# A change to a kernel

A Trainium2 kernel in Tile. Each change is traced through the code before it is run; then its result is given, and at the end why.

## The inputs

From the reference program:

~~~python
D_MODEL = 2048
BATCH = 1
SEQ = 256
DEPTH = 2
N_MIXERS = 2
N_RWKV_LAYERS = (DEPTH + 1) // 2
N_DIFF_LAYERS = DEPTH // 2
NORM_EPS = 1e-6
RWKV_HEAD = 64
RWKV_HEADS = D_MODEL // RWKV_HEAD
RWKV_WIDTH = RWKV_HEADS * RWKV_HEAD
DECAY_LORA = 96
ICLR_LORA = 96
GN_EPS = 64e-5
N_SHIFT_PATHS = 6
DIFF_HEAD = 64
DIFF_HEADS = D_MODEL // (2 * DIFF_HEAD)
DIFF_WIDTH = DIFF_HEADS * 2 * DIFF_HEAD
SUBLN_EPS = 1e-5
Q_BLOCK = 128
kernel_name = "rwkv7_diffattn_interleaved_trunk"
_drawn_inputs = setup_inputs
def setup_inputs(seed: int = 0) -> dict:
    key = jax.random.key(seed)
    ks = jax.random.split(key, 24)
    nr, nd = N_RWKV_LAYERS, N_DIFF_LAYERS
    D = D_MODEL
    n = jax.random.normal
    return {
        "x": n(ks[0], (BATCH, SEQ, D), jnp.float32),
        "norm_w": 1.0 + 0.02 * n(ks[1], (DEPTH, D), jnp.float32),
        "rwkv_mu": jax.random.uniform(ks[2], (nr, N_SHIFT_PATHS, D), jnp.float32),
        "rwkv_w_in": n(ks[3], (nr, D, 4 * RWKV_WIDTH), jnp.float32) * D ** -0.5,
        "rwkv_w0": n(ks[4], (nr, D), jnp.float32) - 1.0,
        "rwkv_w1": n(ks[5], (nr, D, DECAY_LORA), jnp.float32) * D ** -0.5,
        "rwkv_w2": n(ks[6], (nr, DECAY_LORA, D), jnp.float32) * (0.1 * DECAY_LORA ** -0.5),
        "rwkv_a0": 0.1 * n(ks[7], (nr, D), jnp.float32),
        "rwkv_a1": n(ks[8], (nr, D, ICLR_LORA), jnp.float32) * D ** -0.5,
        "rwkv_a2": n(ks[9], (nr, ICLR_LORA, D), jnp.float32) * (0.1 * ICLR_LORA ** -0.5),
        "rwkv_k_k": 0.85 + 0.05 * n(ks[10], (nr, D), jnp.float32),
        "rwkv_k_a": 1.0 + 0.05 * n(ks[11], (nr, D), jnp.float32),
        "rwkv_r_k": 0.1 * n(ks[12], (nr, RWKV_HEADS, RWKV_HEAD), jnp.float32),
        "rwkv_ln_w": 1.0 + 0.02 * n(ks[13], (nr, D), jnp.float32),
        "rwkv_ln_b": 0.01 * n(ks[14], (nr, D), jnp.float32),
        "rwkv_w_out": n(ks[15], (nr, RWKV_WIDTH, D), jnp.float32) * RWKV_WIDTH ** -0.5,
        "diff_w_in": n(ks[16], (nd, D, 4 * DIFF_WIDTH), jnp.float32) * D ** -0.5,
        "diff_lambda": 0.1 * n(ks[17], (nd, 4, DIFF_HEAD), jnp.float32),
        "diff_subln_w": 1.0 + 0.02 * n(ks[18], (nd, 2 * DIFF_HEAD), jnp.float32),
        "diff_w_out": n(ks[19], (nd, DIFF_WIDTH, D), jnp.float32) * DIFF_WIDTH ** -0.5,
        "final_norm_w": 1.0 + 0.02 * n(ks[20], (D,), jnp.float32),
    }
def setup_inputs(seed=0):
    import zlib
    import numpy as np
    out = dict(_drawn_inputs(seed))
    spreads = {}
    factors = {'rwkv_w1': 8.0,
     'rwkv_w2': 8.0,
     'rwkv_k_k': 7.46,
     'rwkv_ln_w': 5.66,
     'rwkv_ln_b': 8.0,
     'diff_lambda': 4.499,
     'diff_subln_w': 8.0,
     'final_norm_w': 2.882}
    for name, (base, spread) in spreads.items():
        noise = np.random.default_rng([zlib.crc32(name.encode()), seed]).standard_normal(out[name].shape)
        drawn = base * np.exp(spread * noise) if base else spread * noise
        out[name] = __import__('jax').numpy.asarray(drawn.astype(out[name].dtype))
    for name, factor in factors.items():
        out[name] = (out[name] * factor).astype(out[name].dtype)
    return out
~~~

## The kernel

This version passes the check below. Parts that the changes do not touch are left out, as marked.

~~~python
import math
from contextlib import ExitStack
import concourse.bass as bass
import concourse.tile as tile
from concourse import mybir
from concourse.masks import make_identity
from concourse._compat import with_exitstack
F32 = mybir.dt.float32
F32R = mybir.dt.float32r
AF = mybir.ActivationFunctionType
ALU = mybir.AluOpType
AX = mybir.AxisListType
P = 128
D = 2048
T = 256
NT = T // P
KT = D // P
C = 64
NCH = T // C
NG = 4
NPG = 4
LORA = 96
DECAY_HALF = 0.5 * math.exp(-0.5)
NORM_EPS = 1e-6
GN_EPS = 64e-5
SUBLN_EPS = 1e-5
# ... lines 27 to 37 stand in the diff
    nc = tc.nc
    base = ctx.enter_context(tc.tile_pool(name="base", bufs=1))
    stage = ExitStack()
    pools = {"cur": stage.enter_context(tc.tile_pool(name="start", bufs=1))}
    psp = ctx.enter_context(tc.tile_pool(name="psp", bufs=1, space=bass.MemoryType.PSUM))
# ... lines 43 to 103 stand in the diff
                    break
    def need(*names):
        while not done.issuperset(names):
            yield 0
    def staggered(gens, ready, lag):
        act, n, wait = [], 0, 0
        while act or n < len(gens):
            if n < len(gens) and wait <= 0 and ready(n):
                act.append(gens[n])
                n, wait = n + 1, lag
# ... lines 114 to 120 stand in the diff
    xin = L([P, NT, D], "xin")
    xr = x[0].rearrange("(t p) d -> p t d", p=P)
    halves = [slice(q * 1024, (q + 1) * 1024) for q in range(2)]
    prm = L([P, P], "prm")
    for q in halves:
        for t in range(NT):
            DMA.dma_start(xin[:, t, q], xr[:, t, q])
    DMA.dma_start(prm[0:32, :], norm_w.rearrange("l (k p) -> (l k) p", p=P))
    DMA.dma_start(prm[32:128, :], mu[0].rearrange("s (k p) -> (s k) p", p=P))
    plan = []
    def rows(w, k0, n, c0):
        plan.extend((w, k0 + i, c0) for i in range(0, n, 2))
    for s in (1, 0, 2, 3):
        for j in range(NG):
            rows(w_in[0], 0, KT, s * D + 512 * j)
# ... lines 136 to 138 left out
    for j in range(NG):
        for s in range(4):
            rows(d_w_in[0], 0, KT, s * D + 512 * j)
# ... lines 142 to 146 left out
    def fetch(i):
        if i < len(plan):
            w, k0, c0 = plan[i]
            raws[i] = S([P, 2, 512], "wraw", RAW)
            DMA.dma_start(raws[i], w[k0 * P:(k0 + 2) * P, c0:c0 + 512].rearrange("(k p) c -> p k c", p=P))
    def high(i):
        if i < len(plan):
            his[i] = S([P, 2, 512], "whi", LEAD + 1, F32R)
            A.copy(his[i], raws[i])
    def low(i):
        if i < len(plan):
            los[i] = S([P, 2, 512], "wlo", LEAD + 1, F32R)
            V.tensor_tensor(los[i], raws[i], his[i].bitcast(F32), op=ALU.subtract)
# ... lines 160 to 162 left out
    DMA.dma_start(prm2[0:16, :], k_k[0].rearrange("(k p) -> k p", p=P))
    DMA.dma_start(prm2[16:32, :], k_a[0].rearrange("(k p) -> k p", p=P))
# ... lines 165 to 181 left out
    def gemm(xs, n, tok, evac, each=None):
        ps = [big_bank(), big_bank()]
        for kp in range(n):
# ... lines 185 to 189 left out
            hi, lo, xk = his.pop(i0), los.pop(i0), xs[kp]
# ... lines 191 to 211 left out
    ident = S([P, P], "ident")
    make_identity(nc, ident)
    eps = S([P, 4], "eps")
# ... lines 215 to 221 left out
        A.activation(r, ss, AF.Sqrt, bias=eps[:, 0:1], scale=1.0 / n)
# ... lines 223 to 238 left out
    for _ in range(20):
# ... lines 240 to 260 left out
    def pair(late=False):
# ... lines 262 to 272 left out
        yield from staggered([mix_pairs(path, kp, xs) for kp in range(KT // 2)], lambda n: True, 1)
    def spill(shape, tag):
        return [dr.tile(shape, F32, name=f"{tag}{j}") for j in range(NG)]
    rd = spill([NPG, P, T], "rd")
    kd_ = spill([NPG, P, T], "kd")
    vdr = spill([T, 512], "vdr")
    yd = spill([T, 512], "yd")
    ard = spill([NPG, P, T], "ard")
    ppd = spill([NPG, P, T], "ppd")
    bkd = spill([NPG, P, 2 * T], "bkd")
    def save_ch(dst, name):
        def evac(ps):
            for i in range(2):
                ev = S([P, 512], "ev", 3)
                A.copy(ev, ps[i])
                store(dst[2 * i:2 * i + 2].rearrange("b p t -> p b t"), ev.rearrange("p (b t) -> p b t", b=2),
                      name if i == 1 else None)
        return evac
    def save_tok(dst, name):
        def evac(ps):
            for t in range(NT):
                ev = S([P, 512], "ev", 3)
                A.copy(ev, ps[t])
                store(dst[t * P:(t + 1) * P], ev, name if t == NT - 1 else None)
        return evac
    tw = S([LORA + 1, T], "tw")
    ta = S([LORA, T], "ta")
    nc.gpsimd.memset(tw[LORA:LORA + 1, :], 1.0)
    def lora():
        for path, wl, dst in ((1, w1s, tw), (4, a1s, ta)):
            ps = I("us")
            for k in range(KT + 4):
                if k < KT:
                    m = L([P, T], "lmx", 8)
                    mix(path, k, m)
                    if k == 0:
                        ms = []
                    ms.append(m)
                if k >= 4:
                    mm(ps[0:LORA, 0:T], wl[:, k - 4, :], ms[k - 4], start=(k == 4), stop=(k == KT + 3))
                if k % 4 == 3:
                    yield 1
            if path == 1:
                A.activation(dst[0:LORA, :], ps[0:LORA, 0:T], AF.Tanh)
            else:
                V.tensor_copy(dst, ps[0:LORA, 0:T])
        next_stage("rwkv")
        top("keys")
        sd_ = L([P, NPG, P], "sd")
        nc.gpsimd.memset(sd_, 0.0)
        state["sd"] = sd_
        done.add("lora")
    state = {}
    def chunks(ap):
        return ap.rearrange("p (c t) -> p c t", c=NCH)
    gs, wss, zfs = [dict() for _ in range(NG)], {}, {}
    def key_loads(j, q):
        b = 4 * j + q
        kb = Y([P, T], "kb", 2)
        DMA.dma_start(kb, kd_[j][q])
        w2s = Y([LORA + 1, P], "w2s", 2)
        DMA.dma_start(w2s[0:LORA, :], w2[0, :, b * P:(b + 1) * P])
        DMA.dma_start(w2s[LORA:LORA + 1, :], w0[0:1, b * P:(b + 1) * P])
        a2s = Y([LORA, P], "a2s", 2)
        DMA.dma_start(a2s, a2[0, :, b * P:(b + 1) * P])
        return kb, w2s, a2s
    def keys():
        yield from need("lora", "k0")
# ... lines 341 to 343 left out
        for j in range(NG):
            if j == 2:
                yield from need("W0")
                yield 0.3
            rns = gs[j]["rns"] = L([P, NPG, NCH], "rns", 4)
            dcy = gs[j]["dcy"] = L([P, NPG, NCH - 1], "dcy", 4)
            if j % 2 == 0:
                wss[j] = L([P, 2, NPG, NCH, C], "ws")
            ws = wss[j - j % 2][:, j % 2]
            for q in range(NPG):
                b = 4 * j + q
                kb, w2s, a2s = nxt
                if q == NPG - 1 and j < NG - 1:
                    yield from need(f"k{j + 1}")
                if b < 4 * NG - 1:
                    nxt = key_loads((b + 1) // 4, (b + 1) % 4)
                tz = I("ka")
                for t in range(NT):
                    mm(tz[:, t * P:(t + 1) * P], tw[:, t * P:(t + 1) * P], w2s, start=True, stop=True)
# ... lines 363 to 369 stand in the diff
                A.activation(ti, tz[:, T:2 * T], AF.Tanh, bias=ha0[:, b:b + 1], scale=0.5)
                yield 1.1
                ln = I("ka")
                for t in range(NT):
                    mm(ln[:, 130 * t:130 * t + 130], th[:, t * P:(t + 1) * P], mtri.rearrange("p h j -> p (h j)"),
                       start=True, stop=True)
                for c in range(NCH):
                    for h in range(2):
                        mm(ln[64 * h:64 * h + 64, 260 + c:261 + c], sq[64 * h:64 * h + 64, c * C:(c + 1) * C],
                           ind[64 * h:64 * h + 64, h:h + 1], start=True, stop=True)
                pp = Y([P, NCH, 65], "pp", 1)
                pi = Y([P, NCH, 65], "th", 2)
                A.activation(pp.rearrange("p c j -> p (c j)"), ln[:, 0:260], AF.Exp, scale=-DECAY_HALF)
                A.activation(pi.rearrange("p c j -> p (c j)"), ln[:, 0:260], AF.Exp, scale=DECAY_HALF)
                bkc = Y([P, NCH, 2, C], "bkc", 1)
                for e, (bias, scale) in enumerate(((hkk, hkk), (oka, hka))):
                    A.activation(bkc[:, :, e, :], chunks(ti), AF.Identity, bias=bias[:, b:b + 1],
                                 scale=scale[:, b:b + 1])
                V.tensor_scalar(rns[:, q], ln[:, 260:260 + NCH], 1e-24, None, op0=ALU.max)
                V.reciprocal(rns[:, q], rns[:, q])
                ar0 = Y([P, T], "ar0", 1)
                V.scalar_tensor_tensor(chunks(ar0), chunks(kb), nkk[:, b:b + 1], pp[:, :, 0:64], op0=ALU.mult,
                                       op1=ALU.mult)
                V.tensor_tensor(chunks(kb), chunks(kb), pi[:, :, 1:65], op=ALU.mult)
                V.tensor_tensor(dcy[:, q, :], pp[:, 0:3, 64], pi[:, 1:4, 0], op=ALU.mult)
                yield -0.8
                for e in range(2):
                    V.tensor_tensor(bkc[:, :, e, :], bkc[:, :, e, :], chunks(kb), op=ALU.mult)
                store(ppd[j][q].rearrange("p (c t) -> p c t", c=NCH), pp[:, :, 1:65])
                store(ard[j][q], ar0)
                store(bkd[j][q], bkc.rearrange("p c e t -> p (c e t)"), f"K{j}" if q == NPG - 1 else None)
                yield 0.8
                gb = I("ka")
                gbv = gb[:, 0:T].rearrange("p (c t) -> p c t", c=NCH)
                for c in range(NCH):
                    for h in range(2):
                        s = slice(64 * h, 64 * h + 64)
                        mm(gbv[s, c, :], bkc[s, c, 0, :], ar0[s, c * C:(c + 1) * C], start=True, stop=True)
                V.tensor_tensor(ws[:, q], gbv, rns[:, q, :].unsqueeze(2).broadcast_to([P, NCH, C]), op=ALU.mult)
            done.add(f"B{j}")
        top("late")
        done.add("keys")
    def inverse(j):
# ... lines 413 to 415 left out
        zf = L([P, n, C], "zf", 2)
        nc.gpsimd.memset(zf, 0.0)
        zp = L([P, 32, 32], "zp")
        nc.gpsimd.memset(zp, 1.0)
        nc.gpsimd.affine_select(out=zp, in_=zp, pattern=[[-1, 32], [1, 32]], compare_op=ALU.is_equal, fill=0.0,
                                base=0, channel_multiplier=0)
        wp = L([P, 32, n], "wp")
        ws = wss[j].rearrange("p g q c t -> p (g q c) t")
        for q in range(4):
            s = slice(32 * q, 32 * q + 32)
            o = 32 * (q % 2)
            V.transpose(out=wp[s], in_=ws[s, :, o:o + 32].rearrange("p c t -> p t c"))
            if q % 2 == 0:
                A.copy(zf[s, :, 32:64], ws[s, :, 32:64])
            yield -1.1 if q < 3 else -0.5
        done.add(f"W{j}")
        for t in range(31, 0, -1):
            tmp = L([P, 256], "itmp", 1)
            tv = tmp[:, 0:(32 - t) * t].rearrange("p (n i) -> p n i", n=32 - t)
            V.tensor_tensor(tv, wp[:, t, 0:t].unsqueeze(1).broadcast_to([P, 32 - t, t]),
                            zp[:, t:32, t:t + 1].broadcast_to([P, 32 - t, t]), op=ALU.mult)
            V.tensor_tensor(zp[:, t:32, 0:t], zp[:, t:32, 0:t], tv, op=ALU.add)
            yield -0.7 if t > 1 else -1.1
        for q in range(4):
            s = slice(32 * q, 32 * q + 32)
            o = 32 * (q % 2)
            V.transpose(out=zf[s, :, o:o + 32].rearrange("p c k -> p k c"), in_=zp[s])
            yield -1.1
        zt = L([P, n, 32], "zp")
        for q in (0, 2):
            s = slice(32 * q, 32 * q + 32)
            V.transpose(out=zt[s], in_=zf[s, :, 0:32])
            yield -1.1 if q == 0 else 0.1
        m1 = L([P, n, 32], "wp")
        for g in range(2):
            b = m * g
            m1p = I("qa")
            for i in range(m):
                for h in range(2):
                    s, d = slice(64 * h, 64 * h + 32), slice(64 * h + 32, 64 * h + 64)
                    mm(m1p[d, i * 32:i * 32 + 32], zf[s, b + i, 32:64], zt[s, b + i, :], start=True, stop=True)
            for p0 in (32, 96):
                A.copy(m1[p0:p0 + 32, b:b + m], m1p[p0:p0 + 32].rearrange("p (c t) -> p c t", c=m))
            yield 0.1
            zps = I("qa")
            for i in range(m):
                for h in range(2):
                    s, d = slice(64 * h, 64 * h + 32), slice(64 * h + 32, 64 * h + 64)
                    mm(zps[s, i * 32:i * 32 + 32], m1[d, b + i, :], zf[d, b + i, 32:64], start=True, stop=True)
            for p0 in (0, 64):
                A.copy(zf[p0:p0 + 32, b:b + m, 32:64], zps[p0:p0 + 32].rearrange("p (c t) -> p c t", c=m))
            yield 0.1
        zfs[j] = zfs[j + 1] = zf
        done.add(f"I{j}")
# ... lines 470 to 527 stand in the diff
        def load_v(n):
            if n < N:
                uvs[n] = Y([P, NPG, 2, C], "uv3") if n % 3 == 2 else L([P, NPG, 2, C], ("uv1", "uv2")[n % 3])
                DMA.dma_start(uvs[n][64:128].rearrange("p q h n -> p (q h n)"),
# ... lines 532 to 538 stand in the diff
            g, c = gs[n // NCH], n % NCH
# ... lines 540 to 553 stand in the diff
                accs[n] = I("ka").rearrange("p (q h n) -> p q h n", q=NPG, h=2)
                for q in range(NPG):
                    for h in range(2):
                        from_values(n, q, h)
# ... lines 558 to 564 stand in the diff
            A.copy(xs[64:128], xyv[0:64, :, 1, :])
            if c == NCH - 1:
                done.add(f"C{j}")
# ... lines 568 to 574 stand in the diff
                for h in range(2):
                    s = slice(64 * h, 64 * h + 64)
                    mm(usv[s, q, :], zf[s, z0 + q * NCH + c, :], xs[s, q, :], start=True, stop=True)
            for h in range(2):
# ... lines 579 to 592 stand in the diff
                    if c == 0:
                        V.tensor_tensor(sd[s, :, s], dsv[s], dbc, op=ALU.mult)
                    else:
                        V.tensor_tensor(sd[s, :, s], dsv[s], sd[s, :, s], op=ALU.add)
                        V.tensor_tensor(sd[s, :, s], sd[s, :, s], dbc, op=ALU.mult)
            ahead = n + 1 < N and ready(n + 1)
            if ahead:
                accs[n + 1] = I("ka").rearrange("p (q h n) -> p q h n", q=NPG, h=2)
            for q in range(NPG):
                for h in range(2):
                    halves_(xyv, g, uv, c, q, h, False, 1)
                    if ahead:
                        from_values(n + 1, q, h)
            ye = uv[64:128].rearrange("p q h n -> p (q h n)")
            A.copy(ye, xyv[64:128].rearrange("p q h n -> p (q h n)"))
            store(yd[j][c * C:(c + 1) * C], ye, f"S{j}" if c == NCH - 1 else None)
            yield 1
    ys = {}
    def bc_heads(ap, n=8):
        return ap.unsqueeze(2).broadcast_to([P, n, 512 // n])
    def gated(j):
        for t in range(NT):
            gt = ys["pw"][:, j, t]
            th = S([P, 512], "ev", 3)
            A.activation(th, gt, AF.Tanh, scale=0.5)
            yield 1
            V.scalar_tensor_tensor(gt, th, 1.0, gt, op0=ALU.add, op1=ALU.mult)
        done.add(f"g{j}")
    def gate(j):
        def evac(ps):
            if j == 0:
                ys["pw"] = S([P, NG, NT, 512], "big")
            for t in range(NT):
# ... lines 626 to 682 stand in the diff
            yield from need(f"P{j}")
            yield 1
            for kp in range(2):
                yield from need(f"g3.{2 * j + kp}")
                ps = I("ka")
                for i in range(2):
                    for t in range(NT):
                        transpose(out=ps[:, i * T + t * P:i * T + (t + 1) * P],
                                     in_=ys["pw"][:, j, t, (2 * kp + i) * P:(2 * kp + i + 1) * P], identity=ident)
                xk = pair()
                psv = ps.rearrange("p (i t) -> p i t", i=2)
                A.activation(xk[:, 0], psv, AF.Copy, scale=0.5)
                V.scalar_tensor_tensor(xk[:, 1], psv, 0.5, xk[:, 0].bitcast(F32), op0=ALU.mult, op1=ALU.subtract)
                yts[j // 2].append(xk)
                yield 1
            done.add(f"T{j}")
    xs = {p: [] for p in (0, 2, 3, 5)}
    def first_pairs(kp):
        flip(kp)
        yield 1
        yield from mix_pairs(2, kp, xs[2])
    def beginning():
        yield from staggered([first_pairs(kp) for kp in range(KT // 2)], lambda n: True, 1)
        start(lora(), 1)
    first = beginning()
    next(first)
    low(0)
    next(first)
    next(first)
    for i in range(1, LEAD):
        high(i)
        low(i)
        if i + 1 < LEAD:
# ... lines 716 to 721 stand in the diff
    kkc = par[:, 128:144]
    rkc = par[:, 160:176]
    nkk, hkk, hka, oka, ha0 = (der[:, 16 * i:16 * i + 16] for i in range(5))
    subw = der[:, 80:81]
    def tables():
        nc.gpsimd.memset(ind, 0.0)
        nc.gpsimd.memset(ind[0:64, 0:1], 1.0)
        nc.gpsimd.memset(ind[64:128, 1:2], 1.0)
        nc.gpsimd.memset(mask, 1.0)
        for h in range(2):
            for i, op in ((0, ALU.is_gt), (1, ALU.is_ge)):
                m = mask[64 * h:64 * h + 64, i, :]
                nc.gpsimd.affine_select(out=m, in_=m, pattern=[[1, C]], compare_op=op, fill=0.0, base=0,
                                        channel_multiplier=-1)
        nc.gpsimd.memset(mtri, 0.0)
        for h in range(2):
            m = mtri[64 * h:64 * h + 64, h, :]
            nc.gpsimd.memset(m, 1.0)
            nc.gpsimd.affine_select(out=m, in_=m, pattern=[[1, 65]], compare_op=ALU.is_ge, fill=0.0, base=-1,
                                    channel_multiplier=-1)
        for _ in range(8):
            yield 1
        for h in range(2):
            m = mtri[64 * h:64 * h + 32, h, :]
            V.tensor_scalar(m, m, -1.0, None, op0=ALU.add)
# ... lines 747 to 752 stand in the diff
        V.tensor_scalar(oka, par[:, 144:160], -0.5, 1.0, op0=ALU.mult, op1=ALU.add)
        V.tensor_scalar(ha0, par[:, 176:192], 0.5, None, op0=ALU.mult)
        V.tensor_scalar(subw, par[:, 192:193], 0.5 * (1.0 - LAMBDA_INIT), None, op0=ALU.mult)
    start(first, 0)
    start(tables(), 1)
    for rank, s in ((0, scans), (2, queries), (3, keys), (4, inverses), (5, posts), (1, turns)):
        start(s(), rank)
    n = KT // 2
    for name, path, nxt in (("k", 2, 0), ("r", 0, 3), ("v", 3, 5), ("g", 5, None)):
        for j in range(NG):
            if j == NG - 1 and nxt is not None:
                start(mixer(nxt, xs[nxt]), 1)
            evac = {"k": lambda: save_ch(kd_[j], f"k{j}"), "r": lambda: save_ch(rd[j], f"r{j}"),
                    "v": lambda: save_tok(vdr[j], f"v{j}"), "g": lambda: gate(j)}[name]()
            gemm(xs[path], n, name in "vg", evac, lambda kp: done.add(f"{name}{j}.{kp}"))
    ss1 = S([P, NT, 4], "ss1")
    acc, xt = [], []
    def turn(cb):
        for t in range(NT):
            sq = L([P, 512], "psq", 1)
            A.activation(sq, acc[cb][:, t], AF.Square, accum_out=ss1[:, t, cb:cb + 1])
        yield 1
        for kp in range(2):
            tp = I("ka")
            for i in range(2):
                k = 2 * kp + i
                for t in range(NT):
                    transpose(out=tp[:, i * T + t * P:i * T + (t + 1) * P],
                                 in_=acc[cb][:, t, k * P:(k + 1) * P], identity=ident)
            xk = pair(cb >= 2)
            for i in range(2):
                k = 4 * cb + 2 * kp + i
                A.activation(xk[:, 0, i], tp[:, i * T:(i + 1) * T], AF.Copy, scale=par[:, 16 + k:17 + k])
            for i in range(2):
                k = 4 * cb + 2 * kp + i
                V.scalar_tensor_tensor(xk[:, 1, i], tp[:, i * T:(i + 1) * T], par[:, 16 + k:17 + k],
                                       xk[:, 0, i].bitcast(F32), op0=ALU.mult, op1=ALU.subtract)
            xt.append(xk)
            yield 1
        done.add(f"X{cb}")
# ... lines 793 to 813 left out
        V.tensor_reduce(tot, ss, axis=AX.X, op=ALU.add)
# ... lines 815 to 821 left out
        V.tensor_scalar(rsh, rs1, 0.5, None, op0=ALU.mult)
# ... lines 823 to 849 left out
        V.tensor_reduce(ls, lv, axis=AX.X, op=ALU.add)
# ... lines 851 to 855 left out
    def head(j, h, d):
# ... lines 857 to 872 left out
        for t, (b0, b1) in enumerate(segs):
            for m in range(2):
                A.activation(sc[:, m, b0:b1], sc[:, m, b0:b1], AF.Exp, bias=mx[:, t, m:m + 1],
                             accum_out=sm[:, t, m:m + 1])
# ... lines 877 to 882 left out
        at = L([P, 384], "at", 2)
# ... lines 884 to 887 left out
        tp = I("xy")
# ... lines 889 to 906 left out
        yield from staggered([head(j, h, d) for h in range(4)], lambda h: True, 2)
        A.activation(ssq, ssq, AF.Sqrt, bias=eps[:, 2:3], scale=1.0 / 128)
        V.reciprocal(ssq, ssq)
        V.tensor_tensor(ssq, ssq, i0, op=ALU.mult)
# ... lines 911 to 935 left out
    for j in range(NG):
        d = {}
        def scaled(e):
            def evac(ps):
                dst = d["qk"[e]] = L([P, 4, T], ("qt", "kt2")[e], 2)
# ... lines 941 to 1012 left out
def kernel(**inputs):
# ... lines 1014 to 1019 left out
    arrays, args = {}, []
    for name in _INS:
        a = _np.ascontiguousarray(inputs[name])
        arrays[f"in_{name}_dram"] = a
        args.append(nc.dram_tensor(f"in_{name}_dram", a.shape, _mybir.dt.from_np(a.dtype), kind="ExternalInput").ap())
    for i, (shape, dtype) in enumerate(_OUTS):
        dt = _mybir.dt.from_np(_np.dtype(dtype))
        args.append(nc.dram_tensor(f"out_{i}_dram", shape, dt, kind="ExternalOutput").ap())
# ... lines 1028 to 1032 left out
~~~

## The check

Each version is built for the chip and then run in the instruction-level simulator with its race detector on. The run must end, and the outputs must be finite and agree with the reference within bounds. A version can fail by a data race, a semaphore race, a deadlock, NaN or inf, wrong values, a read of memory that it has not written, or a refusal by the build. The simulator fills memory that was never written with NaN and refuses most reads of bytes that still belong to an earlier tile. Tile gives a tile its slot at its first write; tiles of one tag take their slots in the order in which the code first writes them, while other ready work may be reordered; a deadlock over slots is found when the kernel is built.

## Change 1, to the kernel above

~~~diff
--- before.py
+++ after.py
@@ -27,11 +27,12 @@
 LAMBDA_INIT = 0.8 - 0.6 * math.exp(-0.3 * 1)
 N_DIFF_HEADS = 16
 MASKED = 1e30
+SLACK = 1.0
 BANKS = {"gm": 2, "ka": 2, "qa": 2, "xy": 1, "us": 1}
 LEAD = 3
 RAW = 4
 NR = 6
-LIMITS = (9, 9, 3, 4, 2.5, 3)
+LIMITS = (8, 8, 6, 5, 4, 7)
 @with_exitstack
 def rwkv_diff_trunk(ctx, tc, x, norm_w, mu, w_in, w0, w1, w2, a0, a1, a2, k_k, k_a, r_k, ln_w, ln_b,
                     w_out, d_w_in, d_lam, d_subw, d_w_out, fin_w, out):
@@ -43,61 +44,151 @@
     dr = ctx.enter_context(tc.tile_pool(name="dr", bufs=1, space=bass.MemoryType.DRAM))
     ctx.enter_context(tc.manual_schedule())
     uid = [0]
+    slots, turns_, rows_ = {}, {}, {}
+    def place(tile_, ring, bufs):
+        n = turns_[ring] = turns_.get(ring, -1) + 1
+        slots[tile_.name] = (ring, n % bufs)
+        rows_[tile_.name] = math.prod(tile_.shape[1:])
+        return tile_
     def S(shape, tag, bufs=1, dt=F32):
         uid[0] += 1
-        return base.tile(shape, dt, name=f"{tag}_{uid[0]}", tag=tag, bufs=bufs)
+        return place(base.tile(shape, dt, name=f"{tag}_{uid[0]}", tag=tag, bufs=bufs), "S" + tag, bufs)
     def L(shape, tag, bufs=1, dt=F32):
         uid[0] += 1
-        return pools["cur"].tile(shape, dt, name=f"{tag}_{uid[0]}", tag=tag, bufs=bufs)
+        return place(pools["cur"].tile(shape, dt, name=f"{tag}_{uid[0]}", tag=tag, bufs=bufs), "L" + tag, bufs)
     over = ExitStack()
     def top(name):
         over.close()
         pools["top"] = over.enter_context(tc.tile_pool(name=name, bufs=1))
     def Y(shape, tag, bufs=1, dt=F32):
         uid[0] += 1
-        return pools["top"].tile(shape, dt, name=f"{tag}_{uid[0]}", tag=tag, bufs=bufs)
+        return place(pools["top"].tile(shape, dt, name=f"{tag}_{uid[0]}", tag=tag, bufs=bufs), "Y" + tag, bufs)
     def next_stage(name):
         over.close()
         stage.close()
         pools["cur"] = stage.enter_context(tc.tile_pool(name=name, bufs=1))
     def I(tag):
         uid[0] += 1
-        return psp.tile([P, 512], F32, name=f"{tag}_{uid[0]}", tag=tag, bufs=BANKS[tag])
-    PE, DMA = nc.tensor, nc.sync
-    A = nc.scalar
-    clock = {"pe": 0.0, "dve": 0.0}
-    class Vector:
+        return place(psp.tile([P, 512], F32, name=f"{tag}_{uid[0]}", tag=tag, bufs=BANKS[tag]), tag, BANKS[tag])
+    PE = nc.tensor
+    free = {"pe": 0.0, "dve": 0.0, "act": 0.0, "sp": 0.0, "dma": 0.0}
+    wrote, seen, late = {}, {}, [0.0]
+    def part(ap):
+        dims = list(ap.ap)
+        if str(ap.space).endswith(bass.MemoryType.DRAM):
+            return ap.name, (0, 1, ap.offset, ap.offset + 1 + sum((n - 1) * st for st, n in dims), None)
+        row = rows_[ap.name]
+        lo, p0 = ap.offset % row, ap.offset // row
+        at = {lo}
+        if math.prod(n for st, n in dims[1:]) <= 32:
+            for st, n in dims[1:]:
+                at = {o + i * st for o in at for i in range(n)}
+        else:
+            at = None
+        return slots[ap.name], (p0, p0 + dims[0][1], lo, lo + 1 + sum((n - 1) * st for st, n in dims[1:]), at)
+    def meets(a, b):
+        return (a[0] < b[1] and b[0] < a[1] and a[2] < b[3] and b[2] < a[3]
+                and (a[4] is None or b[4] is None or bool(a[4] & b[4])))
+    def covers(a, b):
+        return (a[0] <= b[0] and a[1] >= b[1] and a[2] <= b[2] and a[3] >= b[3]
+                and (a[4] is None or b[4] is not None and a[4] >= b[4]))
+    def after(table, k, box, eng, t):
+        for other, by, end in table.get(k, ()):
+            if by != eng and meets(box, other):
+                t = max(t, end + 0.07)
+        return t
+    def given(eng, cost, outs, ins):
+        t = free["sp" if eng == "dma" else eng]
+        outs, ins = [part(a) for a in outs] , [part(a) for a in ins]
+        for k, box in ins:
+            t = after(wrote, k, box, eng, t)
+        for k, box in outs:
+            t = after(seen, k, box, eng, after(wrote, k, box, eng, t))
+        if eng == "dma":
+            free["sp"] = t + 0.35
+            n = outs[0][1] if outs[0][1][1] > 1 else ins[0][1]
+            t = max(free["sp"] + 1.6, free["dma"])
+            cost = (n[1] - n[0]) * (n[3] - n[2]) * 4 / 240e3
+        end = t + cost
+        free[eng] = end
+        for k, box in outs:
+            wrote[k] = [w for w in wrote.get(k, ()) if not covers(box, w[0])] + [(box, eng, end)]
+            seen[k] = [r for r in seen.get(k, ()) if not covers(box, r[0])]
+        for k, box in ins:
+            seen[k] = [r for r in seen.get(k, ()) if not (r[1] == eng and covers(box, r[0]))] + [(box, eng, end)]
+        if eng != "pe":
+            late[0] = max(late[0], end)
+    class Engine:
+        def __init__(self, ns, eng, base, rate):
+            self.ns, self.eng, self.base, self.rate = ns, eng, base, rate
         def __getattr__(self, op):
-            fn = getattr(nc.vector, op)
+            fn = getattr(self.ns, op)
             def issue(*args, **kw):
                 dst = args[0] if args else kw["out"]
-                src = [a for a in args[1:3] if hasattr(a, "shape")] + ([kw["in_"]] if "in_" in kw else [])
+                rest = list(args[1:]) + [v for k, v in kw.items() if k not in ("out", "accum_out")]
+                src = [a for a in rest if hasattr(a, "shape")]
                 n = max(math.prod(a.shape[1:]) for a in [dst] + src)
-                clock["dve"] = max(clock["dve"], clock["pe"]) + 0.09 + n * 0.00104
+                cost = self.base + n * self.rate
+                if op == "scalar_tensor_tensor":
+                    cost += 0.06
+                if op == "transpose":
+                    cost = 2.03
+                if "accum_out" in kw:
+                    cost += 0.19
+                given(self.eng, cost, [dst] + ([kw["accum_out"]] if "accum_out" in kw else []), src)
                 return fn(*args, **kw)
             return issue
-    V = Vector()
+    V = Engine(nc.vector, "dve", 0.155, 0.00104)
+    A = Engine(nc.scalar, "act", 0.2, 0.00082)
+    class Queue:
+        def dma_start(self, dst, src):
+            given("dma", 0.0, [dst], [src])
+            nc.sync.dma_start(dst, src)
+    DMA = Queue()
     def mm(out, lhsT, rhs, start, stop, **kw):
-        n = math.prod(rhs.shape[1:]) * (1.0 if rhs.dtype == F32R else 4.0) / 2400
-        clock["pe"] += max(0.055, n)
+        n = math.prod(rhs.shape[1:])
+        if rhs.dtype == F32R:
+            cost = 0.231 * n / 512 if n > 256 else 0.118
+        else:
+            big_ = lhsT.shape[0] * math.prod(lhsT.shape[1:])
+            cost = 0.042 if big_ <= 1024 else 0.075 if big_ <= 8192 and n <= 64 else max(0.43 * n / 256, 0.21 if big_ > 8192 else 0.166)
+        given("pe", cost, [out], [lhsT, rhs])
         PE.matmul(out, lhsT, rhs, start=start, stop=stop, **kw)
     def transpose(out, in_, identity):
-        clock["pe"] += 0.215
+        given("pe", 0.109, [out], [in_])
         PE.transpose(out=out, in_=in_, identity=identity)
     live, done, stores = [], set(), []
     def store(dst, src, name=None):
         stores.append((dst, src, name))
     def start(gen, rank):
-        live.append([rank, gen, 1])
+        live.append([rank, gen, 1, 0.0])
         live.sort(key=lambda s: s[0])
-    def pump(free=False):
+    class Ask(float):
+        def __new__(cls, price, *banks):
+            a = float.__new__(cls, price)
+            a.banks = banks
+            return a
+    def bank_free(tag, n):
+        k = turns_.get(tag, -1) + 1 + n
+        return max([0.0] + [end for _, by, end in seen.get((tag, k % BANKS[tag]), ()) if by != "pe"])
+    def timely(s):
+        if s[2] < 0:
+            return True
+        t = s[3]
+        banks = getattr(s[2], "banks", ())
+        for i, tag in enumerate(banks):
+            t = max(t, bank_free(tag, banks[:i].count(tag)))
+        return t <= free["pe"] + SLACK
+    def pump(any_=False):
         for dst, src, name in stores:
             DMA.dma_start(dst, src)
             done.add(name or "")
         stores.clear()
         for s in list(live):
-            while free or max(0.0, clock["dve"] - clock["pe"]) + abs(s[2]) <= LIMITS[s[0]]:
+            while any_ or (timely(s) and max(0.0, free["dve"] - free["pe"]) + abs(s[2]) <= LIMITS[s[0]]):
+                late[0] = 0.0
                 s[2] = next(s[1], None)
+                s[3] = late[0]
                 if s[2] is None:
                     live.remove(s)
                 if s[2] is None or s[2] >= 0:
@@ -114,7 +205,8 @@
             wait -= 1
             price = [next(a, None) for a in act]
             act = [a for a, c in zip(act, price) if c is not None]
-            yield sum(c for c in price if c is not None)
+            asked = [c for c in price if c is not None]
+            yield Ask(sum(asked), *[b for c in asked for b in getattr(c, "banks", ())])
     def until(*names):
         while not done.issuperset(names):
             pump(True)
@@ -363,7 +455,7 @@
                 mm(tz[:, T:2 * T], a2s, ta, start=True, stop=True)
                 th = Y([P, 260], "th", 2)[:, 0:T]
                 A.activation(th, tz[:, 0:T], AF.Tanh, scale=0.5)
-                V.tensor_scalar(th, th, 1.0, None, op0=ALU.add)
+                A.activation(th, th, AF.Identity, bias=eps[:, 3:4])
                 sq = Y([P, T], "sq", 1)
                 A.activation(sq, kb, AF.Square, scale=kkc[:, b:b + 1])
                 ti = Y([P, T], "ti", 1)
@@ -470,58 +562,59 @@
     def inverses():
         for j in (0, 2):
             yield from inverse(j)
-    def query(j, q):
-        g, b = gs[j], 4 * j + q
-        if q == 0:
+    def query(j, c):
+        g, n = gs[j], j * NCH + c
+        if c == 0:
             g["G"], g["cont"] = [], []
             g["bon"] = L([P, NT, NPG, 2], "bon", 4)
-        rt = L([P, T], "rt", 1)
-        DMA.dma_start(rt, rd[j][q])
-        ppr = L([P, T], "ppr", 1)
-        DMA.dma_start(ppr, ppd[j][q])
-        bkc = L([P, NCH, 2, C], "bkq", 2)
-        DMA.dma_start(bkc.rearrange("p c e t -> p (c e t)"), bkd[j][q])
-        slot = b % NR
-        place, tag, n = (Y, "cont2", NR - 5) if slot > 4 else (S, "acc", 4) if slot else (L, "cont", 1)
-        cont = place([P, 2, NCH, P], tag, n)
-        ar = cont[:, 0].rearrange("p c (a t) -> p c a t", a=2)
-        DMA.dma_start(ar[:, :, 0, :], ard[j][q].rearrange("p (c t) -> p c t", c=NCH))
+        cs = slice(c * C, (c + 1) * C)
+        rt = L([P, NPG, C], "rt", 1)
+        DMA.dma_start(rt, rd[j][:, :, cs].rearrange("q p t -> p q t"))
+        ppr = L([P, NPG, C], "ppr", 1)
+        DMA.dma_start(ppr, ppd[j][:, :, cs].rearrange("q p t -> p q t"))
+        bkc = L([P, NPG, 2, C], "bkq", 2)
+        DMA.dma_start(bkc.rearrange("p q e t -> p q (e t)"),
+                      bkd[j][:, :, c * P:(c + 1) * P].rearrange("q p t -> p q t"))
+        slot = n % NR
+        where, tag, k = (Y, "cont2", NR - 5) if slot > 4 else (S, "acc", 4) if slot else (L, "cont", 1)
+        cont = where([P, 2, NPG, P], tag, k)
+        ar = cont[:, 0].rearrange("p q (a t) -> p q a t", a=2)
+        DMA.dma_start(ar[:, :, 0, :], ard[j][:, :, cs].rearrange("q p t -> p q t"))
         yield 0.8
-        V.tensor_tensor(ar[:, :, 1, :], chunks(rt), chunks(ppr), op=ALU.mult)
-        pr = L([P, T], "pr", 1)
-        V.scalar_tensor_tensor(chunks(pr), ar[:, :, 1, :], rkc[:, b:b + 1], bkc[:, :, 1, :], op0=ALU.mult,
-                               op1=ALU.mult)
-        yield 1.3
-        gm_ = Y([P, 2, NCH, P], "G2", NR - 5) if b % NR > 4 else L([P, 2, NCH, P], "G", 5)
+        V.tensor_tensor(ar[:, :, 1, :], rt, ppr, op=ALU.mult)
+        pr = L([P, NPG, C], "pr", 1)
+        V.tensor_tensor(pr, ar[:, :, 1, :], bkc[:, :, 1, :], op=ALU.mult)
+        yield Ask(1.5, "qa", "qa")
+        gm_ = Y([P, 2, NPG, P], "G2", NR - 5) if n % NR > 4 else L([P, 2, NPG, P], "G", 5)
         gps = [I("qa"), I("qa")]
-        for c in range(NCH):
+        for q in range(NPG):
             for h in range(2):
                 s = slice(64 * h, 64 * h + 64)
-                mm(gps[h][:, c * P:(c + 1) * P], bkc[s, c].rearrange("p e t -> p (e t)"), cont[s, 0, c],
+                mm(gps[h][:, q * P:(q + 1) * P], bkc[s, q].rearrange("p e t -> p (e t)"), cont[s, 0, q],
                    start=True, stop=True)
         for h in range(2):
-            V.tensor_tensor(gm_[:, h], gps[h].rearrange("p (c t) -> p c t", c=NCH),
-                            mask.rearrange("p a t -> p (a t)").unsqueeze(1).broadcast_to([P, NCH, P]),
+            V.tensor_tensor(gm_[:, h], gps[h].rearrange("p (q t) -> p q t", q=NPG),
+                            mask.rearrange("p a t -> p (a t)").unsqueeze(1).broadcast_to([P, NPG, P]),
                             op=ALU.mult)
-        yield 0.2
+        yield Ask(0.2, "qa", "qa")
         tp = I("qa")
-        for c in range(NCH):
-            transpose(out=tp[:, c * P:(c + 1) * P], in_=bkc[:, c].rearrange("p e t -> p (e t)"), identity=ident)
-        A.copy(cont[:, 1].rearrange("p c t -> p (c t)"), tp)
+        for q in range(NPG):
+            transpose(out=tp[:, q * P:(q + 1) * P], in_=bkc[:, q].rearrange("p e t -> p (e t)"), identity=ident)
+        A.copy(cont[:, 1].rearrange("p q t -> p (q t)"), tp)
         bps = I("qa")
-        for t in range(NT):
-            mm(bps[:, 2 * t:2 * t + 2], pr[:, t * P:(t + 1) * P], ind, start=True, stop=True)
-        V.tensor_copy(g["bon"][:, :, q, :], bps[:, 0:2 * NT].rearrange("p (t h) -> p t h", t=NT))
+        s = slice(64 * (c % 2), 64 * (c % 2) + 64)
+        for q in range(NPG):
+            mm(bps[s, 2 * q:2 * q + 2], pr[:, q], indk[:, NPG * j + q, :], start=True, stop=True)
+        V.tensor_copy(g["bon"][s, c // 2], bps[s, 0:2 * NPG].rearrange("p (q h) -> p q h", h=2))
         g["G"].append(gm_)
         g["cont"].append(cont)
-        if q == NPG - 1:
-            done.add(f"Q{j}")
+        done.add(f"q{n}")
     def queries():
         yield from need("lora")
-        def ready(b):
-            return done.issuperset({f"r{b // 4}", f"K{b // 4}"} | ({f"C{(b - NR) // 4}"} if b >= NR else set())
-                                   | ({"keys"} if b == 5 else set()))
-        yield from staggered([query(b // 4, b % 4) for b in range(4 * NG)], ready, 2)
+        def ready(n):
+            return done.issuperset({f"r{n // NCH}", f"K{n // NCH}"} | ({f"c{n - NR}"} if n >= NR else set())
+                                   | ({"keys"} if n == 5 else set()))
+        yield from staggered([query(n // NCH, n % NCH) for n in range(NCH * NG)], ready, 2)
     def scans():
         N = NCH * NG
         uvs, accs = {}, {}
@@ -532,7 +625,7 @@
                               vdr[n // NCH][(n % NCH) * C:(n % NCH + 1) * C])
         def halves_(xyv, g, uv, c, q, h, values, e):
             s = slice(64, 128) if values else slice(0, 64)
-            mm(xyv[64 * e:64 * e + 64, q, h, :], g["G"][q][s, h, c, 64 * e:64 * e + 64], uv[s, q, h, :],
+            mm(xyv[64 * e:64 * e + 64, q, h, :], g["G"][c][s, h, q, 64 * e:64 * e + 64], uv[s, q, h, :],
                start=values and q == 0 and h == 0,
                stop=(not values or (c == 0 and e == 0)) and q == NPG - 1 and h == 1, skip_group_check=not values and c > 0)
         def from_values(n, q, h):
@@ -540,14 +633,14 @@
             for e in range(2):
                 halves_(accs[n], g, uvs[n], c, q, h, True, e)
         def ready(n):
-            return done.issuperset({f"v{n // NCH}", f"Q{n // NCH}"})
+            return done.issuperset({f"v{n // NCH}", f"q{n}"})
         yield from need("v0", "keys")
         load_v(0)
         yield 1
         yield 1
         for n in range(N):
             j, c = n // NCH, n % NCH
-            yield from need(f"v{j}", f"Q{j}", f"I{j - j % 2}")
+            yield from need(f"v{j}", f"q{n}", f"I{j - j % 2}")
             sd, g, uv = state["sd"], gs[j], uvs[n]
             zf, z0 = zfs[j], (j % 2) * NPG * NCH
             if n not in accs:
@@ -558,7 +651,7 @@
             xyv = accs.pop(n)
             if c > 0:
                 for q in range(NPG):
-                    mm(xyv[:, q].rearrange("p h n -> p (h n)"), g["cont"][q][:, 0, c], sd[:, q, :], start=False,
+                    mm(xyv[:, q].rearrange("p h n -> p (h n)"), g["cont"][c][:, 0, q], sd[:, q, :], start=False,
                        stop=q == NPG - 1)
             xs = L([P, NPG, C], "xsc", 1)
             A.copy(xs[0:64], xyv[0:64, :, 0, :])
@@ -568,7 +661,7 @@
             if n + 1 < N:
                 yield from need(f"v{(n + 1) // NCH}")
             load_v(n + 1)
-            yield 1
+            yield Ask(1, "us")
             us = I("us")
             usv = us[:, 0:256].rearrange("p (q n) -> p q n", q=NPG)
             for q in range(NPG):
@@ -579,14 +672,15 @@
                 s = slice(64 * h, 64 * h + 64)
                 V.tensor_tensor(uv[0:64, :, h, :], usv[s], g["rns"][s, :, c:c + 1].broadcast_to([64, NPG, C]),
                                 op=ALU.mult)
-            yield 1
+            yield Ask(1, "xy", "ka")
+            done.add(f"c{n}")
             if c < NCH - 1:
                 ds_ = I("xy")
                 dsv = ds_[:, 0:256].rearrange("p (q n) -> p q n", q=NPG)
                 for q in range(NPG):
                     for h in range(2):
                         s = slice(64 * h, 64 * h + 64)
-                        mm(dsv[s, q, :], g["cont"][q][:, 1, c, s], uv[:, q, h, :], start=True, stop=True)
+                        mm(dsv[s, q, :], g["cont"][c][:, 1, q, s], uv[:, q, h, :], start=True, stop=True)
                 for h in range(2):
                     s = slice(64 * h, 64 * h + 64)
                     dbc = g["dcy"][s, :, c:c + 1].broadcast_to([64, NPG, C])
@@ -626,57 +720,64 @@
                 A.copy(ys["pw"][:, j, t], ps[t])
             start(gated(j), 1)
         return evac
+    def post(j, room):
+        yg, vg = room["y"][j % 2], room["v"][j % 2]
+        DMA.dma_start(yg, yd[j].rearrange("(t p) c -> p t c", p=P))
+        DMA.dma_start(vg, vdr[j].rearrange("(t p) c -> p t c", p=P))
+        yield 1.6
+        mn = L([P, NT, 8], "mn", 2)
+        vr = L([P, NT, 8], "vr", 2)
+        def heads(ap):
+            return ap.rearrange("p (h n) -> p h n", h=8)
+        for t in range(NT):
+            y = yg[:, t]
+            V.tensor_reduce(mn[:, t], heads(y), axis=AX.X, op=ALU.add)
+            V.tensor_scalar(mn[:, t], mn[:, t], 1.0 / 64, None, op0=ALU.mult)
+            V.tensor_tensor(heads(y), heads(y), bc_heads(mn[:, t]), op=ALU.subtract)
+            yield 1.6 if t == 0 else 0.7
+        sqs = []
+        for t in range(NT):
+            sqs.append(room["q"][:, t])
+            A.activation(sqs[t], yg[:, t], AF.Square)
+            v = vg[:, t]
+            V.tensor_tensor(heads(v), heads(v), bc_heads(gs[j]["bon"][:, t].rearrange("p q h -> p (q h)")),
+                            op=ALU.mult)
+            if t == 0:
+                yield 1.4
+            else:
+                V.tensor_reduce(vr[:, 0], heads(sqs[0]), axis=AX.X, op=ALU.add)
+        yield from need(*([f"P{j - 1}"] if j else []))
+        lnwb = L([P, 2, 512], "wp")
+        for i, w in enumerate((ln_w, ln_b)):
+            DMA.dma_start(lnwb[:, i], w[0:1, 512 * j:512 * j + 512].broadcast_to([P, 512]))
+        yield 0.7
+        V.tensor_reduce(vr[:, 1], heads(sqs[1]), axis=AX.X, op=ALU.add)
+        yield 1.4
+        A.activation(vr, vr, AF.Sqrt, bias=eps[:, 1:2], scale=1.0 / 64)
+        for t in range(NT):
+            V.tensor_tensor(vg[:, t], vg[:, t], lnwb[:, 1], op=ALU.add)
+        yield 1.6
+        V.reciprocal(vr, vr)
+        for t in range(NT):
+            y = yg[:, t]
+            V.tensor_tensor(heads(y), heads(y), bc_heads(vr[:, t]), op=ALU.mult)
+            V.tensor_tensor(y, y, lnwb[:, 0], op=ALU.mult)
+            yield 1.4
+        yield from need(f"g{j}")
+        for t in range(NT):
+            y, gt = yg[:, t], ys["pw"][:, j, t]
+            V.tensor_tensor(y, y, vg[:, t], op=ALU.add)
+            V.tensor_tensor(gt, y, gt, op=ALU.mult)
+            if t == 0:
+                yield 1.4
+        done.add(f"P{j}")
     def posts():
-        yield from need("I2")
-        for j in range(NG):
-            yield from need(f"S{j}")
-            lnwb = L([P, 2, 512], "wp")
-            for i, w in enumerate((ln_w, ln_b)):
-                DMA.dma_start(lnwb[:, i], w[0:1, 512 * j:512 * j + 512].broadcast_to([P, 512]))
-            yg = L([P, NT, 512], "ws")
-            DMA.dma_start(yg, yd[j].rearrange("(t p) c -> p t c", p=P))
-            vg = L([P, NT, 512], "zp")
-            DMA.dma_start(vg, vdr[j].rearrange("(t p) c -> p t c", p=P))
-            yield 0
-            yield 1.3
-            mn = L([P, NT, 8], "mn", 1)
-            vr = L([P, NT, 8], "vr", 1)
-            def heads(ap):
-                return ap.rearrange("p (h n) -> p h n", h=8)
-            sqs = []
-            for t in range(NT):
-                y = yg[:, t]
-                V.tensor_reduce(mn[:, t], heads(y), axis=AX.X, op=ALU.add)
-                V.tensor_scalar(mn[:, t], mn[:, t], 1.0 / 64, None, op0=ALU.mult)
-                V.tensor_tensor(heads(y), heads(y), bc_heads(mn[:, t]), op=ALU.subtract)
-                sqs.append(S([P, 512], "ev", 3))
-                A.activation(sqs[t], y, AF.Square)
-                yield 1.3
-            for t in range(NT):
-                v = vg[:, t]
-                V.tensor_tensor(heads(v), heads(v), bc_heads(gs[j]["bon"][:, t].rearrange("p q h -> p (q h)")),
-                                op=ALU.mult)
-                V.tensor_reduce(vr[:, t], heads(sqs[t]), axis=AX.X, op=ALU.add)
-                if t == NT - 1:
-                    A.activation(vr, vr, AF.Sqrt, bias=eps[:, 1:2], scale=1.0 / 64)
-                yield 1.3
-            for t in range(NT):
-                V.tensor_tensor(vg[:, t], vg[:, t], lnwb[:, 1], op=ALU.add)
-            yield 1.3
-            V.reciprocal(vr, vr)
-            for t in range(NT):
-                y = yg[:, t]
-                V.tensor_tensor(heads(y), heads(y), bc_heads(vr[:, t]), op=ALU.mult)
-                V.tensor_tensor(y, y, lnwb[:, 0], op=ALU.mult)
-                yield 1.3
-            yield from need(f"g{j}")
-            for t in range(NT):
-                y, gt = yg[:, t], ys["pw"][:, j, t]
-                V.tensor_tensor(y, y, vg[:, t], op=ALU.add)
-                V.tensor_tensor(gt, y, gt, op=ALU.mult)
-                if t == 0:
-                    yield 1.3
-            done.add(f"P{j}")
+        yield from need("I2", "S0")
+        a, b = L([P, 2, NT, 512], "ws"), L([P, 2, NT, 512], "zf", 2)
+        room = {"y": (a[:, 0], b[:, 0]), "v": (L([P, NT, 512], "zp"), b[:, 1]), "q": a[:, 1]}
+        def ready(j):
+            return done.issuperset({f"S{j}"} | ({f"P{j - 2}"} if j > 1 else set()))
+        yield from staggered([post(j, room) for j in range(NG)], ready, 1)
     yts = [[], []]
     def turns():
         for j in range(NG):
@@ -716,6 +817,7 @@
             fetch(RAW - 1 + i)
         next(first)
     ind = S([P, 2], "ind")
+    indk = S([P, KT, 2], "indk")
     mask = S([P, 2, C], "mask")
     mtri = S([P, 2, 65], "mtri")
     der = S([P, 16 * 5 + 1], "der")
@@ -747,6 +849,7 @@
         pps = I("xy")
         transpose(out=pps[:, 0:65], in_=prm2, identity=ident[0:65, 0:65])
         V.tensor_copy(par[:, 128:193], pps[:, 0:65])
+        V.tensor_tensor(indk, ind.unsqueeze(1).broadcast_to([P, KT, 2]), rkc.unsqueeze(2).broadcast_to([P, KT, 2]), op=ALU.mult)
         V.tensor_scalar(nkk, kkc, -1.0, None, op0=ALU.mult)
         V.tensor_scalar(hkk, kkc, 0.5, None, op0=ALU.mult)
         V.tensor_scalar(hka, par[:, 144:160], 0.5, None, op0=ALU.mult)
~~~

### Trace

1. Inventory in diff order.
 - Constants: `SLACK` is added and `LIMITS` gets new values (six entries, ranks 0 to 5).
 - Helpers: `place` records a ring slot per tile; `given`, `part` and `Engine` replace the old clock; `A` and `DMA` become wrappers; `Ask`, `timely` and `bank_free` gate `pump`.
 - `staggered` yields an `Ask`.
 - keys: the `+1.0` on `th` moves from V to A, with `bias=eps[:, 3:4]`.
 - `query`: one chunk c with four head pairs, instead of one pair with four chunks; tags rt, ppr, bkq, cont/acc/cont2, pr, G/G2 and bon; banks qa.
 - scans: indices swapped to `g["G"][c]` and `g["cont"][c]`; new names `q{n}` and `c{n}`.
 - posts: up to two groups in flight over hand-shared tiles in ws, zf and zp; mn and vr go to 2 slots.
 - New tile `indk` [P,16,2], written in `tables`.

2. Wrappers. `issue` still ends in `return fn(*args, **kw)`, and `Queue.dma_start` forwards to `nc.sync`, so engines and operands stay. With `manual_schedule`, only the emission order moves. `rows_[ap.name]` needs every SBUF or PSUM operand to come from S, L, Y or I; all printed allocations do, DRAM tiles leave `part` early, and `big_bank` is among the left-out lines. `Ask` overrides only `__new__`, so the extra arguments do not upset `float`. The old local `place` in `query` is now `where`, which avoids shadowing the helper.

3. Can `timely` starve a stream? It needs `t <= free["pe"] + SLACK`. Where `until` waits for something, it calls `pump(True)`, and `any_` skips the test. Order changes, but no step is lost.

4. `A.activation(th, th, AF.Identity, bias=eps[:, 3:4])`. The value must be 1.0. `eps = S([P, 4], "eps")` already has four columns, and printed code uses 0, 1 and 2; the fill stands in left-out lines. That a fourth column exists suggests it is filled, but nothing printed gives its value. This stays a residual risk. The Trainium skill describes a bias read as a [128,1] pointer operand, so the form is legal.

5. Query shapes. `rd[j]` is [4,128,256]; `[:, :, cs]` rearranged is [128,4,64], equal to `rt`. `bkd[j]` was stored as `p (c e t)`, so columns c*128 to c*128+127 are e,t of chunk c, equal to `bkc` [128,4,2,64]. `ppd` and `ard` slice the same way. `cont` is [P,2,4,128], 1024 floats as before. Consumers: `g["G"][c][s, h, q, ...]` fits `gm_` [P,2,NPG,P]; `g["cont"][c][:, 0, q]` and `[:, 1, q, s]` fit as well. Lists are appended in the order n, since `staggered` starts queries in order and each has the same steps.

6. The bonus. Formerly `pr` held the factor `rkc[:, b:b+1]`; now `indk[:, NPG*j+q, :]` holds ind times `rkc` column 4j+q. `rkc` is 16 columns, KT is 16, so the broadcasts agree. `bps[s, 2q:2q+2]` has M=64 at partition 64*(c%2), and the copy goes to `bon[s, c // 2]`: token c*64+i sits at partition 64*(c%2)+i of t=c//2. For c=3 that is t=1, partitions 64 to 127. Each matmul has start and stop, so clearing the bits between q's harms no sum. Who writes `indk` first? `tables` does, after about eight yields; the queries need `lora`, `r0` and `K0`, which come through long GEMM work and keys, itself a reader of later `tables` outputs. Closed.

7. Query slots under lag 2. Query n runs in rounds r to r+3, n+1 from r+2. `rt` of n is read at r+1 and rewritten at r+2. `pr` of n is read at r+3; n+1 writes `pr` at r+3 too, but `act` order puts n first. `bkq` has two slots; n+2 loads at r+4, after n's transposes at r+3.

8. Reuse of cont and G. Query n (≥6) needs `c{n - 6}`. `done.add(f"c{n}")` stands before the reads of `g["cont"][c][:, 1, q, s]` and the last `halves_` reads. Can query n+6 get in between? No yield lies between the add and the final `yield 1`, so those reads are emitted first. Rings: n%6 in 1..4 use the four acc slots, n%6 in 0..4 the five G slots; thus n=7 falls on the slots of n=1, n=6 on those of n=0, and n=15 on those of n=9. n=5 waits for `keys`, after `top("late")`. Scans also start from `keys`, and scan 0 needs only `q0`, so there is no circle.

9. Banks. `ahead` needs `q{n+1}`, so `g["G"]` is filled for `from_values`. `accs[n+1]` and `xyv` occupy both ka slots only within one step; other printed ka users write and read theirs inside one step. The qa pairs are also read in the step that writes them. The Trainium skill makes two engines on one bank and quadrant an error, and Tile orders such accesses.

10. Posts, sizes. `a` [P,2,2,512] is 2048 floats, equal to ws [P,2,4,4,64]; `b` fits zf (32·64), and `[P,NT,512]` fits zp. All are requested after `I2` and `S0`. `b` is the third zf tile and takes the slot of zf 0, read by scans 0 to 7; its first write is in post 1, after `S1`. Closed by `ready`'s `f"S{j}"`.

11. Posts, shared q room. `a[:, 1]` serves all posts. Post 0 in round 5 writes `sqs[1]` and reduces `sqs[0]`; post 1, one round behind, then writes `sqs[0]`. In round 6 post 0 reduces `sqs[1]` before post 1 writes it. Post 1 parks at `need(P0)` with `sqs[1]` unread: can post 2 overwrite it? Post 2 starts only after `P0`; post 1 stands earlier in `act`, passes `need` in the very round of `P0`, and reduces one round later, before post 2's fourth step. Posts 2 and 3 repeat this with `P1`.

12. Other post buffers. y and v alternate by j%2, and post j waits for `P{j-2}`. `lnwb` in wp is requested after `P{j-1}`, when its former reads are emitted. mn and vr have two slots for two posts. The arithmetic is unchanged: mean, variance over 64, `y*rstd*w + (v*bon + b)`, gate. Stores mark `S{j}` only after the DMA is emitted.

13. Names. `q{n}` and `c{n}` clash with no printed name; the later stage is partly left out. Space grows by roughly 128 bytes for indk and 128 for mn and vr.

14. Weighing. No printed line yields a certain fault. The riskiest new access is the shared `room["q"]`, closed by the act order of `staggered` together with `ready`'s `f"P{j - 2}"`. Unseen remains the value of `eps` column 3. The forecast is that the version should pass.

Verdict before the run: it passes the check (chance of passing: 80 in 100).

### Result

The version passed the check.

## Why change 1 passed

A near version failed with a data race:

~~~text
PsumBankConflict: PSUM bank conflict (core 0): PE WRITE(ka_745_4349) and the earlier PE WRITE(ka_745_4349) both use PSUM bank 3, partitions 0-31, and nothing orders them: the earlier instruction is PE instruction #2439 and engine PE is only synchronized with PE instructions through #2402. PSUM collision: two Tensor Engine matmuls from different row tiles (stationary operands at SBUF partitions 0 and 64, tiling mode 64x128) write the same PSUM bank quadrant (partitions 0-127 and 0-127) without ordering. The PE array runs different row tiles of one tiling mode concurrently; on trn2 this is NRT error 1004 (PSUM_COLLISION) at 4 or more fp32 columns per matmul and silently wrong sums at 1-2 colum [cut]
~~~

From that version to this one:

~~~diff
--- before.py
+++ after.py
@@ -33,5 +33,5 @@
 RAW = 4
 NR = 6
-LIMITS = (8, 8, 6, 5, 5, 6)
+LIMITS = (8, 8, 6, 5, 4, 7)
 @with_exitstack
 def rwkv_diff_trunk(ctx, tc, x, norm_w, mu, w_in, w0, w1, w2, a0, a1, a2, k_k, k_a, r_k, ln_w, ln_b,
@@ -411,5 +411,7 @@
         next_stage("rwkv")
         top("keys")
-        state["sd"] = L([P, NPG, C], "sd")
+        sd_ = L([P, NPG, P], "sd")
+        nc.gpsimd.memset(sd_, 0.0)
+        state["sd"] = sd_
         done.add("lora")
     state = {}
@@ -650,8 +652,6 @@
             if c > 0:
                 for q in range(NPG):
-                    for h in range(2):
-                        s = slice(64 * h, 64 * h + 64)
-                        mm(xyv[:, q, h, :], g["cont"][c][s, 0, q], sd[s, q, :], start=False,
-                           stop=q == NPG - 1 and h == 1)
+                    mm(xyv[:, q].rearrange("p h n -> p (h n)"), g["cont"][c][:, 0, q], sd[:, q, :], start=False,
+                       stop=q == NPG - 1)
             xs = L([P, NPG, C], "xsc", 1)
             A.copy(xs[0:64], xyv[0:64, :, 0, :])
@@ -682,7 +682,12 @@
                         s = slice(64 * h, 64 * h + 64)
                         mm(dsv[s, q, :], g["cont"][c][:, 1, q, s], uv[:, q, h, :], start=True, stop=True)
-                if c > 0:
-                    V.tensor_tensor(sd, dsv, sd, op=ALU.add)
-                V.tensor_tensor(sd, sd if c > 0 else dsv, g["dcy"][:, :, c:c + 1].broadcast_to([P, NPG, C]), op=ALU.mult)
+                for h in range(2):
+                    s = slice(64 * h, 64 * h + 64)
+                    dbc = g["dcy"][s, :, c:c + 1].broadcast_to([64, NPG, C])
+                    if c == 0:
+                        V.tensor_tensor(sd[s, :, s], dsv[s], dbc, op=ALU.mult)
+                    else:
+                        V.tensor_tensor(sd[s, :, s], dsv[s], sd[s, :, s], op=ALU.add)
+                        V.tensor_tensor(sd[s, :, s], sd[s, :, s], dbc, op=ALU.mult)
             ahead = n + 1 < N and ready(n + 1)
             if ahead:
~~~

The riskiest place is the state term of the scan, which change 1 re-indexes to `g["cont"][c][:, 0, q]`. It accumulates into a `ka` bank, and Tile gives two TensorE writes queue order only. The deciding rule is in the Trainium skill's PSUM page and in the message: different row tiles must not write one bank and quadrant at the same time, and matmul order does not prevent it.

The near version ran, per q, `mm(xyv[:, q, h, :], g["cont"][c][s, 0, q], sd[s, q, :], start=False, ...)` for both h. The stationary operand is [64,128], at partitions 0 and 64, and all 128 output partitions lie in one bank. That fits the message's mode 64x128 and partitions 0-127; the pair is likely the h=0 and h=1 matmuls, since the message names no source lines. Disjoint columns do not help.

This version issues one matmul per q, with K=128 from partition 0, so there is one row tile. It stays correct because `nc.gpsimd.memset(sd_, 0.0)` clears the off-diagonal blocks and updates write only `sd[s, :, s]`, so each head's columns see only that head's state. The kernel before change 1 had this form too. In `query`, both row tiles occur, but `gps[h]` gives each its own bank.

On a chip. No chip run of this version is shown, and a pass in the simulator leaves that open.

The trace in hindsight. The forecast was right. Steps 7, 8, 10 and 11 decided it by order and slots, and their recounts agree. The trace never tested row tiles, the near version's fault: step 9 weighs only "two engines on one bank and quadrant", and steps 5 and 9 pass the K=128 state matmul and the separate `gps[h]` banks without asking.

Step 8 is false in "scan 0 needs only `q0`": besides the `keys` that the step names, the code also needs `v0` and `I0`; no circle follows.

Step 4 rested on left-out lines; the pass settles that `eps` column 3 holds a usable value. The `big_bank` lines in step 2 were also unseen.

To carry over. When matmul operands are re-indexed in a kernel that slices the contraction at partitions 0 and 64, check that both row tiles of one tiling mode never write one PSUM bank and quadrant without ordering; queue order on TensorE and disjoint columns do not make that safe.
